# A change to a kernel

A Trainium2 kernel in raw Bass. Each change is traced through the code before it is run; then its result is given, and at the end why.

## The inputs

From the reference program:

~~~python
D_MODEL = 1024
BATCH = 1
SEQ = 256
DEPTH = 2
GRID_W = 64
CTX_LEN = 256
HEAD_DIM = 64
ATTN_HEADS = 8
KV_HEADS = 2
Q_PER_KV = ATTN_HEADS // KV_HEADS
ATTN_WIDTH = ATTN_HEADS * HEAD_DIM
KV_WIDTH = KV_HEADS * HEAD_DIM
WINDOW = 128
BLOCK = 128
FOURIER_GROUPS = 4
FOURIER_GROUP_DIM = 64
FOURIER_WIDTH = FOURIER_GROUPS * FOURIER_GROUP_DIM
CONV_GROUPS = 4
CONV_WIDTH = 256
CONV_TAPS = 3
MIX_WIDTH = ATTN_WIDTH + FOURIER_WIDTH + CONV_WIDTH
PROJ_SIZES = (ATTN_WIDTH, KV_WIDTH, KV_WIDTH, ATTN_WIDTH,
              FOURIER_WIDTH, FOURIER_WIDTH,
              CONV_WIDTH, CONV_WIDTH, CONV_WIDTH, CONV_WIDTH)
PROJ_WIDTH = 2 * ATTN_WIDTH + 2 * KV_WIDTH + 2 * FOURIER_WIDTH + 4 * CONV_WIDTH
ROPE_FREQS = HEAD_DIM // 4
ROPE_BASE = 10000.0
NORM_EPS = 1e-6
N_EVEN = (DEPTH + 1) // 2
N_ODD = DEPTH // 2
N_MOD = 9
D_FF = 2816
EPS = 1e-6
DA_HEADS = 4
DA_HD = 64
DA_VD = 2 * DA_HD
ML_HEADS = 4
ML_QK = 64
ML_V = 128
ML_CONV = 3
GLA_HEADS = 4
GLA_K = 128
CHUNK = 64
def setup_inputs(seed=0):
    out = dict(first_inputs(seed))
    for name, value in second_inputs(seed + 1).items():
        if name != "x":
            out[name + "_2"] = value
    return out
def setup_inputs(seed=0):
    import zlib
    import numpy as np
    out = dict(_drawn_inputs(seed))
    spreads = {}
    factors = {'b_mod': 3.092,
     'sink': 21.561,
     'conv_b': 8.0,
     'mlstm_conv_b_2': 3.831,
     'mlstm_norm_g_2': 3.322}
    for name, (base, spread) in spreads.items():
        noise = np.random.default_rng([zlib.crc32(name.encode()), seed]).standard_normal(out[name].shape)
        drawn = base * np.exp(spread * noise) if base else spread * noise
        out[name] = jnp.asarray(drawn.astype(out[name].dtype))
    for name, factor in factors.items():
        out[name] = (out[name] * factor).astype(out[name].dtype)
    return out
~~~

## The kernel

This version passes the check below. Parts that the changes do not touch are left out, as marked.

~~~python
import math
from contextlib import ExitStack
import numpy as np
import concourse.bass as bass
from concourse import mybir
F32 = mybir.dt.float32
U32 = mybir.dt.uint32
F32R = mybir.dt.float32r
ALU = mybir.AluOpType
ACT = mybir.ActivationFunctionType
AX = mybir.AxisListType
P = 128
D = 1024
KC = D // P
SEQ = 256
CTX = 256
NT = SEQ + CTX
# ... lines 18 to 26 left out
FC = D_FF // P
# ... lines 28 to 39 left out
FH = FC // 2
# ... lines 41 to 51 left out
        axis, half, f = (p % 64) // 32, (p % 32) // 16, p % 16
# ... lines 53 to 94 left out
class Phase:
    def __init__(self, kind, rises, **kw):
        self.kind, self.rises, self.kw, self.start = kind, rises, kw, {}
    def at(self, name, k=0):
        return self.start.get(name, 0) + k
def gemm_rises(n, per, evac, fed, sumsq):
    r = {"unit_done": n * per, "w_hi": n * per - (0 if fed else LEAD)}
    r["w_ready"] = r["w_hi"]
    for j in range(4):
        r[f"bank_free{j}"] = len(range(j // 2, n, 2)) if evac == "tok" else len(range(j, n, 4))
    if evac == "swiglu":
# ... lines 106 to 114 left out
def plan():
    ph = []
    def add(kind, rises, **kw):
        ph.append(Phase(kind, rises, **kw))
    def take(segs):
# ... lines 120 to 124 left out
        return host, {"mod_rows": segs, "mod_cols": segs, "mod_sum0": segs // 2, "mod_sum1": segs // 2, "mod_kept": segs}
    def gemm(w, col0, n, evac, tok=(0, NT), src="h", ks=(KC,), row0=0, fed=True, peel=False, sumsq=None, hper=0, order=tuple(range(KC)), rises=None, **kw):
        per = 2 if evac == "tok" else len(ks)
        r = gemm_rises(n, per, evac, fed, sumsq)
        for name, count in (rises or {}).items():
            r[name] = r.get(name, 0) + count
        host = None
        if hper:
            host, hosted = take(hper * (n // 4))
            r.update(hosted)
        add("gemm", r, hper=hper, host=host, order=order, w=w, col0=col0, n=n, evac=evac, tok=tok, src=src, ks=ks,
            per=per, step=2 if evac == "tok" else 4, row0=row0, fed=fed, peel=peel or not fed, sumsq=sumsq, **kw)
    def squares(nt):
        add("squares", {"sq_ready": KC, "sq_used": KC - 1, "sums_clear": 1}, nt=nt)
    def norm(mode, nt, n=0, **kw):
        r = {"ms_sum": 1, "rms_ready": 1, "diag_ready": nt // SEQ, "rstd_ready": nt // SEQ}
        if mode == "pre":
            r.update({"t_ready": KC, "hi_ready": KC, "h_ready": KC})
        else:
            r["normed"] = KC * (nt // SEQ)
        add("norm", r, mode=mode, nt=nt, n=n, **kw)
    def feed():
        add("feed", {"w_hi": LEAD, "w_ready": LEAD})
    out_rises = {"hi_ready": KC, "h_ready": KC, "w_hi": LEAD, "w_ready": LEAD}
    queue = [dict(block=b, l=l, seg0=0, segs=(3, 9)[b] * D // SEG) for b in range(2) for l in range(DEPTH)]
    def mod(segs):
        m = dict(queue[0])
        queue[0]["seg0"] += segs
        add("mod", {"mod_rows": segs, "mod_cols": segs, "mod_sum0": segs // 2, "mod_sum1": segs // 2,
                    "mod_kept": segs}, host=None, n=segs, **m)
    def modvec(block, l, parts=(0,), which=(0, 1)):
        add("modvec", {"mod_ready": 1}, block=block, l=l, parts=parts, which=which)
    add("setup", {"rows_T": 1, "rows_sb": 1, "s_ready": 2})
    add("load", {"tokens_T": 8, **{f"bank_free{b}": 1 for b in range(8)}})
    squares(NT)
    for l in range(DEPTH):
        both = l < DEPTH - 1
        nt = NT if both else SEQ
        if l == 0:
            mod(2 * D // SEG)
            feed()
            modvec(0, l, (0,))
            add("constants", {"rows_T": 1, "rows_sb": 1})
            norm("pre", NT, block=0, l=l, n=0)
            gemm(("w_in", l), 0, 4, "copy", dst=0, hper=2)
            gemm(("w_in", l), 512, 4, "copy", dst=4, hper=2)
            gemm(("w_in", l), 1024, 6, "copy", dst=8, hper=4)
            add("gates", {"gates_done": 1}, nt=nt)
            gemm(("w_in", l), 1792, 8, "copy", dst=14, fed=False, hper=4)
            modvec(0, 0, (1,))
            modvec(0, 1, (0,))
        else:
            gemm(("w_in", l), 0, 4, "copy", tok=(0, nt), dst=0, extra="post_c",
                 rises={"rstd_ready": 1, "added": 4, "presq": 3, "pre_added": 2})
            gemm(("w_in", l), 768, 4, "copy", tok=(0, nt), dst=6, extra="sum_c", rises={"presq": 1, "ms_sum": 1, "rms_ready": 1, "diag_ready": 1})
            gemm(("w_in", l), 1280, 4, "copy", tok=(0, nt), dst=10, extra="pre_c", norm=(1, 0), first=0, done=(0, 0, 0),
                 rises={"rstd_ready": 1, "t_ready": 8, "hi_ready": 6, "h_ready": 4})
            add("gates", {"gates_done": 1}, nt=nt)
            gemm(("w_in", l), 1792, 4, "copy", tok=(0, nt), dst=14, extra="pre_c", norm=(1, 0), first=4, done=(8, 6, 4),
                 rises={"hi_ready": 2, "h_ready": 4})
            gemm(("w_in", l), 512, 2, "copy", dst=4)
            gemm(("w_in", l), 2304, 4, "copy", tok=(0, nt), dst=18, fed=False)
            modvec(0, 1, (1,))
            modvec(1, 0, (0,), (0,))
        tiles = TT if both else 2
        na, sets = 8 * tiles, tiles // 2
        add("mix1", {"v_T": 1, "v_sb": 1, "k_swapped": 1, "roped": 1, "gates_done": 1, "scores_ready": na, "negmax_ready": na,
                     "probs_raw": na, "probsT_done": na, "probsT_sb": na, "pv_done": na, "sink_args": tiles, "sink_exp": tiles,
                     "att_kept": tiles, "att_T": 4, "att_gated": 4, "dft1": 2 * sets, "dft1_sb": 2 * sets, "dft2": 2, "dft2_sb": 2,
                     "dft3": 2, "dft3_gated": 2, "conv_done": 1, **({} if both else {"ctx2_T": 4, "ctx2_sb": 4}), **out_rises}, l=l, both=both)
        if both:
            gemm(("w_out", l), 0, 4, "post", tok=(0, nt), dst=0, l=l, sumsq="y", hper=4, order=OUT_ORDER, clear=True, adds=4,
                 rises={"sq_used": 4, "sums_clear": 1})
            host, hosted = take(4)
            add("cross", {**hosted, "unit_done": 4, "w_hi": 4, "w_ready": 4, "x_done": 4, **{f"bank_free{b}": 2 for b in range(4)}, "sq_ready": 8, "sq_used": 6,
                          "ms_sum": 3, "rms_ready": 3, "diag_ready": 3, "rstd_ready": 2, "added": 4, "presq": 4, "pre_added": 2, **HALF_H}, l=l, host=host)
        else:
            gemm(("w_out", l), 0, 4, "post", tok=(0, nt), dst=0, l=l, sumsq="y", hper=2, order=OUT_ORDER, clear=True, adds=4, extra="sum_ctx2", norm=(2, 0), first=-3, done=(0, 0, 0),
                 rises={"sq_used": 4, "sums_clear": 1, "ms_sum": 1, "rms_ready": 1, "diag_ready": 1, "rstd_ready": 1, "presq": 4, "pre_added": 2, "t_ready": 2})
            gemm(("w_out", l), 512, 4, "post", tok=(0, nt), dst=4, l=l, sumsq="y", order=OUT_ORDER, clear=False, adds=3, extra="pre_ctx2", norm=(2, 0),
                 first=1, done=(2, 0, 0), rises={"sq_used": 3, "t_ready": 6, "hi_ready": 8, "h_ready": 8})
            add("mask", {})
    for l in range(DEPTH):
        last = l == DEPTH - 1
        if l:
            modvec(1, l, (0, 1, 2))
        def ffn(i, nt, hpers):
            w = ("ffn_w_in_2", l, i)
            if (l, i) == (0, 0):
                add("head", {"unit_done": 4, "w_hi": 4, "w_ready": 4, "c_done": 2, **{f"bank_free{b}": 1 for b in range(4)}, "ms_sum": 2, "rms_ready": 2,
                             "diag_ready": 2, "rstd_ready": 2, "added": 4, "presq": 4, "pre_added": 2, **HALF_H,
                             "sg_half": 4, "gh_hi": 4, "g_half": 2, "g_ready": 2}, w=w)
            else:
                norm("pre", nt, block=1, l=l, n=2 * i)
            for half in range(2):
                if (l, i, half) == (0, 0, 0):
# ... lines 221 to 227 stand in the diff
            ffn(0, NT, (2, 4, 2, 0))
            modvec(1, 0, (1, 2))
        else:
            ffn(0, NT, (0, 0, 0, 0))
# ... lines 232 to 246 stand in the diff
                         "numden": 8, "mem_done": 8, "roots": 2, "rstds": 2, "att_normed": 1, "mem_normed": 4,
                         "att_T": 4, "mem_T": 4, "osig": 1, "mem_gated": 4, **out_rises}, l=l)
            gemm(("even_w_out_2", 0), 0, 8, "resid", l=l, g=1, sumsq="resid")
        else:
            add("presplit", {"small_hi": 1, "small_lo": 1}, l=l)
            gemm(w, 0, 4, "copy", tok=(0, SEQ), dst=0)
            add("decay_gates", {"lr_done": 1, "lr_sb": 1, "z_done": 8, "z_sb": 8})
            gemm(w, 512, 4, "copy", dst=4, decays="k", rises={"la_ln": 1})
            gemm(w, 1024, 2, "tok", dst="vtok", dst0=0, decays=0, rises={"la_ln": 1, "decayed": 4})
            gemm(w, 1536, 2, "tok", dst="vtok", dst0=2, decays=1, rises={"decayed": 4})
            gemm(w, 2048, 8, "copy", tok=(0, SEQ), dst=8, fed=False)
            add("odd", {"cums": 8, "c_exp": 8, "ckd": 8, "ckd_T": 8, "ckd_sb": 8, "st_done": 8, "st_sb": 8, "masked": 1,
                        "x_exp": 8, "e_exp": 1, "x_in": 8, "xkd_T": 8, "xkd_sb": 8, "a_done": 8, "a_sb": 8,
# ... lines 260 to 266 stand in the diff
    for p in ph:
        p.start = dict(total)
        for k, v in p.rises.items():
            total[k] = total.get(k, 0) + v
    return ph, total
def build_program(nc, t, const, out):
    phases, total = plan()
    seen = {}
    with ExitStack() as stack:
        def sb(name, shape, dt=F32):
            return stack.enter_context(nc.sbuf_tensor(name, shape, dt))
        sizes = {"resid": KC * NT, "big": 24 * NT, "hT": KC * NT, "mixT": KC * NT, "vtok": TT * D + TT * ML_HEADS, "stage": STAGE * KC * P,
                 "scr": 2 * RING * KC * P, "modw": 2 * KC * SEG,
                 "wfbd": 4 * P, "svec": 2 * KC * 32}
        base_of = {}
        end = -(-nc.sbuf_base // 32) * 32
        for name, n in sizes.items():
            base_of[name] = end
            end += 4 * n
        sb("stretch", [P, sum(sizes.values())])
        def over(name, base, at, shape, dt=F32):
            return nc.alloc_sbuf_tensor_at(name, shape, dt, offset=base_of[base] + 4 * at)
        resid = over("resid", "resid", 0, [P, KC, NT])
        big = over("big", "big", 0, [P, 24 * NT])
        big3 = big[:, :].rearrange("p (c n) -> p c n", n=NT)
        vtok = over("vtok", "vtok", 0, [P, TT, D])
        vda = over("vda", "vtok", 0, [P, TT, 4, P])
        vm = over("vm", "vtok", TT * 4 * P, [P, TT, 4, P + 1])
        hT = over("hT", "hT", 0, [P, KC, NT])
        mixT = over("mixT", "mixT", 0, [P, KC, NT])
        stage = over("stage", "stage", 0, [P, STAGE, KC, P])
        scr = over("scr", "scr", 0, [P, 2 * RING * KC * P])
        modw = over("modw", "modw", 0, [P, 2, KC, SEG])
        deep = over("deep", "modw", 0, [P, DEEP, KC, P])
        wgate_p = [over(f"wgate_{n}", "big", (20 + 2 * i) * NT, [P, KC, P], F32R) for i, n in enumerate(("hi", "lo"))]
        wlr_p = [over(f"wlr_{n}", at, 0, [P, KC, 64], F32R) for n, at in (("hi", "wfbd"), ("lo", "svec"))]
        h_hi = over("h_hi", "hT", 0, [P, KC, NT], F32R)
        h_lo = over("h_lo", "mixT", 0, [P, KC, NT], F32R)
        g_hi = over("g_hi", "big", 0, [P, 12, NT], F32R)
        g_lo = over("g_lo", "big", 12 * NT, [P, 12, NT], F32R)
        w_hi = over("w_hi", "scr", 0, [P, RING, KC, P], F32R)
        w_lo = over("w_lo", "scr", 4096, [P, RING, KC, P], F32R)
        modb = sb("modb", [P, 2, SEG])
        modr = sb("modr", [P, 2, SEG])
        cst = sb("cst", [P, KEPT_W + CONST_COLS["mmask"][1]])
        rows1 = sb("rows1", [120, P])
        rows2 = sb("rows2", [47, P])
        cols1 = sb("cols1", [P, 120])
        cols2 = sb("cols2", [P, 47])
        svec = over("svec", "svec", 0, [P, 2, KC, 32])
        modT = [sb(f"modT{i}", [P, 24 if i < 2 else 72, 2]) for i in range(4)]
        modA = [sb(f"modA{i}", [P, 2 if i < 2 else 6, KC, 2]) for i in range(4)]
        ps = stack.enter_context(nc.psum_tensor("ps", [P, 8, BANK], F32))
        epsc = sb("epsc", [P, 1])
        work = vtok[:, :, :].rearrange("p a d -> p (a d)")
        sq = work[:, 0:1024].rearrange("p (s n) -> p s n", n=NT)
        sqsum, diag = work[:, 1024:1536], work[:, 1536:2048]
        sg = work[:, 2560:3584].rearrange("p (s n) -> p s n", n=NT)
        gt = work[:, 3584:4096]
        tnorm = work[:, 2560:4096].rearrange("p (s n) -> p s n", n=NT)
        presq = work[:, 2048:4096].rearrange("p (s n) -> p s n", n=NT)
        tn = work[:, 2560:4096].rearrange("p (s n) -> p s n", n=SEQ)
        def rstd_of(v):
            return ps[:, 6 + v, 0:SEQ]
        ones = sb("ones", [P, SEQ])
        wfbd = over("wfbd", "wfbd", 0, [P, 4, P])
        sinkb = sb("sinkb", [P, DEPTH * HEADS])
        nsink = sb("nsink", [P, DEPTH * HEADS])
        dlam = sb("dlam", [P, 4 * HD])
        small = sb("small", [P, 256])
        wgate = sb("wgate", [P, KC, P])
        gateb = sb("gateb", [64, 2])
        wlr = sb("wlr", [P, KC, 64])
        wgla = sb("wgla", [64, GLA_HEADS * P])
        sems = {}
        def S(name):
            if name not in sems:
                sems[name] = stack.enter_context(nc.semaphore(name))
            return sems[name]
        def up(ins, name, times=1, by=1):
            seen[name] = seen.get(name, 0) + times * by
            return ins.then_inc(S(name), by)
        def C(name):
            a, n = CONST_COLS[name]
            a = KEPT_W if name == "wmask" else a
            return cst[:, a:a + n]
        for n in list(total) + ["consts_in", "rows_in", "tokens_in", "zeroed", "eps_set", "dve_chain", "act_chain", "pool_chain", "out_written"]:
            S(n)
        w_full = [S(f"w_full{s}") for s in range(STAGE)]
        deep_full = [S(f"deep_full{s}") for s in range(DEEP)]
        first_deep = next(p.at("unit_done") for p in phases if p.kind == "gemm" and p.at("mod_rows") == total["mod_rows"])
        mod_full = [S(f"mod_full{s}") for s in range(2)]
        ident = C("ident")
        ropeC, ropeS = C("rope")[:, 0:SEQ], C("rope")[:, SEQ:2 * SEQ]
        dftn = C("dftn").rearrange("p (t c n) -> p t c n", t=2, c=2)
        wmask = [C("wmask")[:, 3 * P:7 * P], C("wmask")[:, 0:4 * P]]
        mmask = C("mmask").rearrange("p (d t k) -> p d t k", d=2, t=2)
        gmask = C("gmask").rearrange("p (d k) -> p d k", d=2)
        restart = C("restart").rearrange("p (d k) -> p d k", d=2)
        onesPP = ones[:, 0:P]
        xstage = vtok[:, :, :]
        G_PRE, G_POST, NORM_G, FINAL_G = 32, 48, 64, 112
        CONV_W, CONV_B, MCONV_W, MCONV_B, DIFF_G, ML_G, GLA_G, GLA_B = 0, 12, 16, 28, 32, 33, 37, 39
        SWAP16 = [i ^ 16 for i in range(32)]
        block = stack.enter_context(nc.Block())
        def weight(key):
            w = t[key[0]]
            for i in key[1:]:
                w = w[i]
            return w
        def evacuated(eng, p):
            for b in range(8):
                if p.at(f"bank_free{b}"):
                    eng.wait_ge(S(f"bank_free{b}"), p.at(f"bank_free{b}"))
            for name in ("mod_sum0", "mod_sum1", "mod_kept"):
# ... lines 382 to 395 stand in the diff
            yield 0, 1
            with eng.Fori(1, segs // 2) as i:
                yield i, segs // 2 - 1
        def hosted(p, j, js):
            k = p.kw
            every = k["step"] // k["hper"] if k["hper"] else 0
            return j // every if every and len(js) == k["step"] and j % every == 0 else None
        def arrival(u, i=0, turn=0):
            if u < first_deep:
                return stage[:, u % STAGE], w_full[u % STAGE], i * (16 * turn // STAGE) + (16 * (u // STAGE) + 16), STAGE
            v = u - first_deep
            return deep[:, v % DEEP], deep_full[v % DEEP], i * (16 * turn // DEEP) + (16 * (v // DEEP) + 16), DEEP
        def splits(p, i, j, rounds):
            k = p.kw
            for s in range(k["per"]):
                x = j * k["per"] + s + LEAD
                if rounds > 1 or k["fed"] or i * k["step"] * k["per"] + x < k["n"] * k["per"]:
                    yield x
        def vectors(eng, rows, parts):
            k = 0
            for name, n in parts:
                eng.dma_start(rows[k:k + n, :], t[name]).then_inc(S("rows_in" if rows is rows1 else "consts_in"), 16)
                k += n
        def sp_setup(eng, p):
            vectors(eng, rows1, ROWS1)
            eng.dma_start(ident, const[:, 0:P]).then_inc(S("rows_in"), 16)
            for i, n in enumerate(("x", "ctx")):
                eng.dma_start(xstage[:, 2 * i:2 * i + 2, :], t[n].rearrange("(a p) d -> p a d", p=P)).then_inc(S("tokens_in"), 16)
            eng.wait_ge(S("zeroed"), ZEROED)
            first = next(q for q in phases if q.kind == "mod")
            for x in range(2):
                sp_segment(eng, first, 0, 2, x)
        def act_loads(eng):
            eng.dma_start(cst[:, P:KEPT_W], const[:, P:KEPT_W]).then_inc(S("consts_in"), 16)
            eng.dma_start(C("wmask"), const[:, CONST_COLS["wmask"][0]:]).then_inc(S("consts_in"), 16)
            vectors(eng, rows2, ROWS2)
            eng.dma_start(sinkb[:, :], t["sink"].partition_broadcast(P)).then_inc(S("consts_in"), 16)
            eng.dma_start(dlam[:, :], t["diff_lambda_2"].partition_broadcast(P)).then_inc(S("consts_in"), 16)
            eng.wait_ge(S("zeroed"), ZEROED)
            for g in range(2):
                eng.dma_start(wfbd[64 * g:64 * g + 64, :, 64 * g:64 * g + 64], t["w_fourier"][g]).then_inc(S("consts_in"), 16)
            evw = t["even_w_in_2"][0].rearrange("(k p) n -> p k n", p=P)
            for g in range(2):
                for d in range(2):
                    at = 3072 + 8 * g + 4 * d
                    eng.dma_start(wgate[:, :, 64 * g + 32 * d:64 * g + 32 * d + 4], evw[:, :, at:at + 4],
                                  allow_slow_non_contiguous=True).then_inc(S("consts_in"), 16)
                    eng.dma_start(gateb[32 * d:32 * d + 4, g:g + 1], t["mlstm_gate_b_2"][8 * g + 4 * d:8 * g + 4 * d + 4, :],
                                  allow_slow_non_contiguous=True).then_inc(S("consts_in"), 16)
            odw = t["odd_w_in_2"][0].rearrange("(k p) n -> p k n", p=P)
            for d in range(2):
                eng.dma_start(wlr[:, :, 32 * d:32 * d + 16], odw[:, :, 3072 + 16 * d:3088 + 16 * d]).then_inc(S("consts_in"), 16)
                eng.dma_start(wgla[32 * d:32 * d + 16, :], t["gla_w_gate_2"][d]).then_inc(S("consts_in"), 16)
        ROWS1 = (("c", 8), ("c_ctx", 8), ("c_2", 8), ("c_ctx_2", 8), ("g_pre", 16), ("g_post", 16), ("norm_g_2", 48), ("final_g_2", 8))
        ROWS2 = (("conv_w", 12), ("conv_b", 4), ("mlstm_conv_w_2", 12), ("mlstm_conv_b_2", 4),
                 ("diff_norm_g_2", 1), ("mlstm_norm_g_2", 4), ("gla_norm_g_2", 2), ("gla_b_gate_2", 8))
        CONST_LOADS = 2 + len(ROWS2) + 2 + 2 + 8 + 4
        ZEROED = 6
        def sp_segment(eng, p, i, per_turn, x):
            m = p.kw["host"] or p.kw
            blk, l = m["block"], m["l"]
            w = (t["w_mod"], t["ada_w_2"])[blk][l].rearrange("(k p) n -> p k n", p=P)
            b = (t["b_mod"], t["ada_b_2"])[blk]
            par = x % 2
            cols = bass.ds((i * per_turn + (m["seg0"] + x)) * SEG, SEG)
            before = p.at(f"mod_sum{par}") + x // 2
            if before or not isinstance(i, int):
                eng.wait_ge(S(f"mod_sum{par}"), i * (per_turn // 2) + before)
            eng.dma_start(modw[:, par], w[:, :, cols]).then_inc(mod_full[par], 16)
            eng.dma_start(modb[0:2, par, :], b[l:l + 1, cols].broadcast_to([2, SEG])).then_inc(mod_full[par], 16)
        def sp_mod(eng, p):
            for i, _ in pairs(eng, p.kw["n"]):
                if isinstance(i, int):
                    continue
                for x in range(2):
                    sp_segment(eng, p, i, 2, x)
        def sp_mask(eng, p):
            eng.wait_ge(S("negmax_ready"), p.at("negmax_ready"))
            a, n = CONST_COLS["mmask"]
            eng.dma_start(C("mmask"), const[:, a:a + n]).then_inc(S("consts_in"), 16)
        def sp_four(eng, p, w, cols, segments=False):
            w3 = w.rearrange("(k p) n -> p k n", p=P)
            for n, col in enumerate(cols):
                u = p.at("unit_done", n)
                slot, full, _, again = arrival(u)
                eng.wait_ge(S("w_ready"), u - again + 1)
                eng.dma_start(slot[:, :, :], w3[:, 0:KC, col:col + P]).then_inc(full, 16)
# ... lines 483 to 492 left out
        def sp_gemm(eng, p):
            k = p.kw
            w, ks, u0, per, step = weight(k["w"]), k["ks"], p.at("unit_done"), k["per"], k["step"]
            w3 = w.rearrange("(k p) n -> p k n", p=P)
            if u0 == first_deep:
                eng.wait_ge(S("mod_rows"), total["mod_rows"])
            for i, js, _ in turns(eng, k["n"], step):
                for j in js:
                    for s in range(per):
                        u = u0 + j * per + s
                        slot, full, _, again = arrival(u)
                        if u >= STAGE:
                            eng.wait_ge(S("w_ready"), i * (step * per) + (u - again + 1))
                        rows = slice(k["row0"], k["row0"] + KC)
                        if k["evac"] == "swiglu":
                            col = i * (2 * P) + (k["col0"] + (j // 2) * P + (j % 2) * D_FF)
                        elif k["evac"] == "tok":
                            col = i * (4 * P) + (k["col0"] + (2 * j + s) * P)
                        else:
                            col = i * (4 * P) + (k["col0"] + j * P)
                            first = k["row0"] + sum(ks[:s])
                            rows = slice(first, first + ks[s])
                        eng.dma_start(slot[:, 0:rows.stop - rows.start, :], w3[:, rows, bass.ds(col, P)]).then_inc(full, 16)
                    x = hosted(p, j, js)
                    if x is not None:
                        sp_segment(eng, p, i, k["hper"], x)
# ... lines 519 to 541 left out
        def pe_rows(eng, p, i, per_turn, x, rounds):
            m = p.kw["host"] or p.kw
            par = x % 2
            eng.wait_ge(mod_full[par], i * (16 * per_turn) + (16 * p.at("mod_rows") + 32 * (x // 2) + 32))
# ... lines 546 to 550 left out
            up(last, "mod_rows", rounds)
# ... lines 552 to 606 left out
        def pe_cross(eng, p):
            u0 = p.at("unit_done")
            w_part, x_part = {"hi": w_hi, "lo": w_lo}, {"hi": h_hi, "lo": h_lo}
            for half in range(2):
                cols = slice(half * SEQ, (half + 1) * SEQ)
                for k in range(4):
# ... lines 613 to 626 left out
                    up(last, "unit_done" if half else "x_done")
# ... lines 628 to 632 left out
        def pe_head(eng, p):
            u0 = p.at("unit_done")
            w_part, x_part = {"hi": w_hi, "lo": w_lo}, {"hi": h_hi, "lo": h_lo}
            for half in (1, 0):
                cols = slice(half * SEQ, (half + 1) * SEQ)
                for q in range(2):
# ... lines 639 to 655 left out
                    up(last, "c_done") if half else up(last, "unit_done", by=2)
# ... lines 657 to 674 left out
        def pe_gemm(eng, p):
            k = p.kw
            a, b = k["tok"]
            ks, u0, per, step, evac = k["ks"], p.at("unit_done"), k["per"], k["step"], k["evac"]
            w_part = {"hi": w_hi, "lo": w_lo}
            x_part = {"hi": h_hi, "lo": h_lo} if k["src"] == "h" else {"hi": g_hi, "lo": g_lo}
            x_ready, x_chunks = ("h_ready", KC) if k["src"] == "h" else ("g_ready", FH)
            def weights(i, u):
                eng.wait_ge(S("w_ready"), i * (step * per) + (u + 1))
# ... lines 684 to 691 left out
            def product(i, j, rounds):
                for s, kc in enumerate(ks):
# ... lines 694 to 697 left out
                    for n in range(kc):
                        c = order[n] if per == 1 else n
                        x = sum(ks[:s]) + c
                        if j == 0:
                            operand(sum(ks[:s]) + n)
                        last = chunk(j, u, c, x, s + n == 0, s == per - 1 and n == kc - 1)
                    up(last, "unit_done", rounds)
            def product_pair(i, rounds):
# ... lines 706 to 708 left out
                for n, x in enumerate(order):
                    operand(n)
                    for j in range(2):
                        last = chunk(j, u0 + j, x, x, n == 0, n == KC - 1)
                        if n == KC - 1:
                            up(last, "unit_done", rounds)
            def token_pair(i, j, rounds):
# ... lines 716 to 727 left out
                up(last, "unit_done", rounds, by=2)
            for i, js, rounds in turns(eng, k["n"], step):
                paired = evac != "tok" and per == 1 and len(js) >= 2
                for j in js:
                    x = hosted(p, j, js)
                    if x is not None:
                        pe_rows(eng, p, i, k["hper"], x, rounds)
                    if evac == "tok":
# ... lines 736 to 741 left out
                    if x is not None:
                        pe_cols(eng, p, i, k["hper"], x, rounds)
# ... lines 744 to 809 left out
        def act_cross(eng, p):
            l, u0, used = p.kw["l"], p.at("unit_done"), p.at("sq_used")
            def keep(half, k):
                cols = slice(half * SEQ, (half + 1) * SEQ)
                eng.wait_ge(S("unit_done"), u0 + k + 1) if half else eng.wait_ge(S("x_done"), p.at("x_done", k + 1))
# ... lines 815 to 844 left out
        def act_head(eng, p):
            u0 = p.at("unit_done")
# ... lines 847 to 855 left out
            def gate(half, q):
                cols, bank = slice(half * SEQ, (half + 1) * SEQ), 2 * q + 1 - half
                eng.wait_ge(S("c_done"), p.at("c_done", q + 1)) if half else eng.wait_ge(S("unit_done"), u0 + 2 * q + 2)
# ... lines 859 to 881 left out
        def act_split(eng, u, i=0, turn=0, rounds=1):
            slot, full, arrived, _ = arrival(u, i, turn)
            eng.wait_ge(full, arrived)
            if u >= RING:
                eng.wait_ge(S("unit_done"), i * turn + (u - RING + 1))
            up(act(w_hi[:, u % RING], slot, ACT.Copy), "w_hi", rounds)
        def act_feed(eng, p, units=range(LEAD)):
            for s in units:
                act_split(eng, p.at("unit_done") + s)
        def act_high(p, c, x, nt, **kw):
            up(act(h_hi[:, c, 0:nt], x, ACT.Copy, **kw), "hi_ready")
        def act_presplit(eng, p):
            if p.kw["l"]:
                eng.wait_ge(S("mod_rows"), p.at("mod_rows"))
            w, parts = (wlr, wlr_p) if p.kw["l"] else (wgate, wgate_p)
            eng.wait_ge(S("unit_done"), p.at("unit_done"))
# ... lines 898 to 902 left out
        def act_gemm(eng, p):
            k = p.kw
            a, b = k["tok"]
            n = b - a
            u0, per, step, evac = p.at("unit_done"), k["per"], k["step"], k["evac"]
            turn = per * step
            if p.at("decayed"):
                eng.wait_ge(S("decayed"), p.at("decayed"))
            for i, js, rounds in turns(eng, k["n"], step, peel=k["peel"]):
                for j in js:
# ... lines 913 to 923 left out
                    if evac == "swiglu" and j % 2 == 0:
                        eng.wait_ge(S("unit_done"), i * turn + (u0 + j + 1))
                        eng.wait_ge(S(f"bank_free{j + 1}"), p.at(f"bank_free{j + 1}") + i)
                        up(act(sg[:, j // 2, 0:n], ps[:, j, 0:n], ACT.Silu), f"bank_free{j}", rounds)
                    elif evac == "tok":
                        eng.wait_ge(S("unit_done"), i * turn + (u0 + 2 * j + 2))
                        up(act(tok_dst(k, i, j, 0), tok_out(j, 0), ACT.Copy), f"bank_free{2 * j}", rounds)
                    elif evac == "copy" and j % 2 and not k["sumsq"]:
                        eng.wait_ge(S("unit_done"), i * turn + (u0 + j + 1))
                        up(act(gemm_dst(k, i, j, n), ps[:, j, 0:n], ACT.Copy), f"bank_free{j}", rounds)
                    if evac == "post":
                        eng.wait_ge(S("unit_done"), u0 + j + 1)
                        act_square(eng, p, ps[:, j, 0:n], i, j, rounds)
                        for v in range(n // SEQ):
                            last = act_post_half(eng, p, k["l"], j, k["dst"] + j, v)
# ... lines 939 to 947 left out
        def tok_dst(k, i, j, half):
            tiles = slice(2 * half, 2 * half + 2)
            if k["dst"] == "vtok":
                return vtok[:, tiles, bass.ds(i * (2 * SEQ) + (k["dst0"] + j) * SEQ, SEQ)].rearrange("p a (g n) -> p a g n", n=P)
            return {"vda": vda, "vm": vm}[k["dst"]][:, tiles, 2 * j:2 * j + 2, 0:P]
        def gemm_dst(k, i, j, n):
            return big[:, bass.ds(i * (4 * NT) + (k["dst"] + j) * NT, n)]
# ... lines 955 to 982 left out
        def dve_rows(eng, p, i, per_turn, x, rounds):
            par = x % 2
            eng.wait_ge(S("mod_rows"), i * per_turn + (p.at("mod_rows") + x + 1))
# ... lines 986 to 1089 left out
        def dve_cross(eng, p):
            l, u0 = p.kw["l"], p.at("unit_done")
# ... lines 1092 to 1108 left out
        def dve_head(eng, p):
            u0 = p.at("unit_done")
# ... lines 1111 to 1121 left out
            def gated(half, q):
                cols, bank, n = slice(half * SEQ, (half + 1) * SEQ), 2 * q + 1 - half, 2 * (1 - half) + q + 1
                eng.wait_ge(S("sg_half"), p.at("sg_half", n))
                if half == 0:
                    eng.wait_ge(S("unit_done"), u0 + 2 * q + 2)
# ... lines 1127 to 1168 left out
        def dve_feed(eng, p, units=range(LEAD)):
            for s in units:
                dve_split(eng, p.at("unit_done") + s)
# ... lines 1172 to 1178 left out
        def dve_gemm(eng, p):
            k = p.kw
            a, b = k["tok"]
            n = b - a
            u0, per, step, evac = p.at("unit_done"), k["per"], k["step"], k["evac"]
            turn = per * step
            def evacuate(i, j, rounds):
                if evac == "post" or evac in ("copy", "swiglu") and (j % 2) != (evac == "swiglu"):
                    return
                eng.wait_ge(S("unit_done"), i * turn + (u0 + j * per + per))
                if evac == "swiglu":
# ... lines 1190 to 1192 left out
                    cols = bass.ds(i * (2 * NT) + (k["dst"] + j // 2) * NT, n)
# ... lines 1194 to 1207 left out
                elif evac == "tok":
# ... lines 1209 to 1211 left out
            for i, js, rounds in turns(eng, k["n"], step, peel=k["peel"]):
                for j in js:
                    seg = hosted(p, j, js)
                    if seg is not None:
                        dve_rows(eng, p, i, k["hper"], seg, rounds)
# ... lines 1217 to 1224 left out
                    if seg is not None:
                        dve_cols(eng, p, i, k["hper"], seg, rounds)
                    if "extra" in k:
                        dve_extra(eng, p, j)
        def pool_sums(eng, p, n, items, step):
# ... lines 1230 to 1233 left out
            for i, js, rounds in turns(eng, items - 1, step):
                for j in js:
                    eng.wait_ge(S("sq_ready"), i * step + (p.at("sq_ready") + j + 1))
                    if p.at("sq_used") + j:
                        eng.wait_ge(S("sq_used"), i * step + (p.at("sq_used") + j))
# ... lines 1239 to 1263 left out
        def pool_gemm(eng, p):
            k = p.kw
            if k["evac"] == "post":
                n = k["tok"][1] - k["tok"][0]
                if k.get("extra") == "sum_ctx2":
                    pool_pairs(eng, p)
                if k["clear"]:
                    eng.wait_ge(S("unit_done"), p.at("unit_done", 1))
# ... lines 1272 to 1278 left out
            elif p.kw["sumsq"]:
                eng.wait_ge(S("unit_done"), p.at("unit_done", 1))
                pool_sums(eng, p, p.kw["tok"][1] - p.kw["tok"][0], p.kw["n"], 4)
# ... lines 1282 to 1561 left out
        def pe_even(eng, p):
# ... lines 1563 to 1628 left out
            def memory(j):
                h, d = j // 2, j % 2
                diagonal, full, across = decay_parts(j)
# ... lines 1632 to 1636 left out
                for r in range(2):
                    for a in range(2):
                        terms = [(diagonal[:, r, a, :], 2 * r + a)]
                        if a != d:
                            terms.append((full[:, r, :], 2 * r + d))
# ... lines 1642 to 1671 left out
        def act_even(eng, p):
# ... lines 1673 to 1720 left out
            for j in range(8):
# ... lines 1722 to 1725 left out
                diagonal, full, across = decay_parts(j)
# ... lines 1727 to 1730 left out
                for r in range(2):
                    for a in range(2):
                        act(diagonal[:, r, a, :], dargs[:, j % 3, r, a, :], ACT.Exp, bias=a_of(2 * r + a))
                    act(full[:, r, :], mrow[:, r, 1 - d, :], ACT.Exp, bias=a_of(2 * r + d), scale=-1.0)
# ... lines 1735 to 1765 left out
        def dve_rows_of_gates(eng, p):
# ... lines 1767 to 1773 left out
            def scan(dst, data, op0, op1, first):
                fw, bw = slice(0, 32), slice(32, 64)
                V.tensor_tensor_scan(dst[fw, SEQ:NT], first(fw, SEQ, NT), data[fw, SEQ:NT], 0.0, op0, op1)
                link(V.tensor_tensor_scan(dst[bw, SEQ:NT][:, ::-1], first(bw, SEQ, NT)[:, ::-1], data[bw, SEQ:NT][:, ::-1], 0.0, op0, op1))
                V.tensor_tensor_scan(dst[fw, 0:SEQ], first(fw, 0, SEQ), data[fw, 0:SEQ], dst[fw, NT - 1:NT], op0, op1)
                link(V.tensor_tensor_scan(dst[bw, 0:SEQ][:, ::-1], first(bw, 0, SEQ)[:, ::-1], data[bw, 0:SEQ][:, ::-1], dst[bw, SEQ:SEQ + 1], op0, op1))
# ... lines 1780 to 1783 left out
        def dve_even(eng, p):
# ... lines 1785 to 1823 left out
            def weighted(j):
                eng.wait_ge(S("decay"), p.at("decay", j + 1))
                eng.wait_ge(S("qk_done"), p.at("qk_done", j // 2 + 1))
                diagonal, full, across = decay_parts(j)
                qk = ps[:, 0:2, :].rearrange("p r (b q) -> p r b q", q=P)
                V.tensor_tensor(diagonal, diagonal, qk[:, :, 0::3, :], ALU.mult)
                V.tensor_tensor(full, full, qk[:, :, 1 + j % 2, :], ALU.mult)
# ... lines 1831 to 2085 left out
        def run(eng, stages):
            for p in phases:
                if p.kind in stages:
                    stages[p.kind](eng, p)
        @block.gpsimd
        def _(eng):
            run(eng, {"cross": pool_cross, "head": pool_head, "squares": pool_squares, "gemm": pool_gemm, "mix1": pool_mix1, "even": pool_even, "odd": pool_odd})
        @block.sync
        def _(eng):
            run(eng, {"setup": sp_setup, "mask": sp_mask, "cross": sp_cross, "head": sp_head, "mod": sp_mod, "gemm": sp_gemm, "store": sp_store})
        @block.tensor
        def _(eng):
            run(eng, {"setup": pe_setup, "cross": pe_cross, "head": pe_head, "constants": pe_constants, "load": pe_load, "mod": pe_mod, "norm": pe_norm, "gemm": pe_gemm,
                      "mix1": pe_mix1, "rows": pe_rows_of_gates, "decay_gates": pe_decay_gates, "even": pe_even, "odd": pe_odd, "store": pe_store})
        @block.scalar
        def _(eng):
            run(eng, {"setup": act_setup, "cross": act_cross, "head": act_head, "load": act_load, "squares": act_squares, "feed": act_feed, "presplit": act_presplit, "gates": act_gates, "rows": act_rows_of_gates, "decay_gates": act_decay_gates, "norm": act_norm, "gemm": act_gemm,
                      "mix1": act_mix1, "even": act_even, "odd": act_odd, "store": act_store})
        @block.vector
        def _(eng):
            run(eng, {"setup": dve_setup, "cross": dve_cross, "head": dve_head, "constants": dve_constants, "load": dve_load, "feed": dve_feed, "presplit": dve_presplit, "rotary": dve_rotary, "rows": dve_rows_of_gates, "decay_gates": dve_decay_gates, "mod": dve_mod, "modvec": dve_modvec, "norm": dve_norm,
                      "gemm": dve_gemm, "mix1": dve_mix1, "even": dve_even, "odd": dve_odd, "store": dve_store})
    for name, n in total.items():
# ... lines 2109 to 2135 left out
def kernel(**inputs):
# ... lines 2137 to 2140 left out
    for name in INPUTS:
        a = np.ascontiguousarray(inputs[name])
        arrays[f"in_{name}"] = a
        aps[name] = nc.dram_tensor(f"in_{name}", a.shape, mybir.dt.from_np(a.dtype), kind="ExternalInput").ap()
    arrays["in_const"] = np.ascontiguousarray(np.concatenate(list(CONST.values()), axis=1))
    const = nc.dram_tensor("in_const", (P, CONST_W), F32, kind="ExternalInput").ap()
    out = nc.dram_tensor("out_0", (1, SEQ, D), F32, kind="ExternalOutput").ap()
# ... lines 2148 to 2150 left out
~~~

## The check

Each version is built for the chip and then run in the instruction-level simulator with its race detector on. The run must end, and the outputs must be finite and agree with the reference within bounds. A version can fail by a data race, a semaphore race, a deadlock, NaN or inf, wrong values, a read of memory that it has not written, or a refusal by the build. The simulator fills memory that was never written with NaN and refuses most reads of bytes that still belong to an earlier tile.

## Change 1, to the kernel above

~~~diff
--- before.py
+++ after.py
@@ -221,7 +221,7 @@
                     gemm(w, 2 * P, 2 * FH - 4, "swiglu", tok=(0, nt), dst=2, hper=hpers[0])
                     modvec(1, 0, (0,), (1,))
                 else:
-                    gemm(w, half * FH * P, 2 * FH, "swiglu", tok=(0, nt), dst=0, hper=hpers[2 * half])
+                    gemm(w, half * FH * P, 2 * FH, "swiglu", tok=(0, nt), dst=0, hper=hpers[2 * half], peel=i and half)
                 gemm(("ffn_w_out_2", l, i), 0, KC, "resid", tok=(0, nt), src="g", ks=(6, 5), row0=half * FH, l=l, g=2 * i,
                      sumsq="resid" if half else None, fed=not (last and i and half), peel=i and half, hper=hpers[2 * half + 1])
         if l == 0:
@@ -232,15 +232,15 @@
         norm("pre", NT, block=1, l=l, n=1)
         w = ("even_w_in_2", 0) if l == 0 else ("odd_w_in_2", 0)
         if l == 0:
-            gemm(w, 0, 8, "copy", dst=0)
+            gemm(w, 0, 8, "copy", dst=0, hper=2)
             add("rotary", {"roped2": 1, "lam_e": 1}, half=0)
             gemm(w, 1024, 2, "tok", dst="vda")
             add("rotary", {"roped2": 1}, half=1)
-            gemm(w, 1536, 4, "copy", dst=8)
+            gemm(w, 1536, 4, "copy", dst=8, hper=2)
             add("presplit", {"small_hi": 1, "small_lo": 1, "lam_ready": 1}, l=l)
             gemm(w, 2048, 2, "tok", dst="vm")
             add("rows", {"gate_rows": 1, "gate_bias": 1, "gate_ln": 1, "rows_ready": 1})
-            gemm(w, 2560, 4, "copy", dst=12, fed=False)
+            gemm(w, 2560, 4, "copy", dst=12, fed=False, hper=2)
             add("even", {"scores_ready": 32, "negmax_ready": 16, "probs_raw": 32, "probs_ready": 16, "probsT_done": 16, "probsT_sb": 16,
                          "pv_done": 16, "att_evac": 16, "att_sq": 16, "conv_lin": 1, "conv_silu": 1, "ones_set": 1,
                          "acol_T": 1, "acol_sb": 1, "ecol_sb": 1, "bcast": 8, "args": 8, "decay": 8, "qk_done": 4, "weighted": 8,
@@ -260,7 +260,7 @@
                         "u_done": 24, "u_sb": 24, "o_done": 4, "r_silu": 1, "o_sq": 8, "o_roots": 1, "o_normed": 4, "o_T": 4,
                         "o_gated": 8, **out_rises}, l=l)
             gemm(("odd_w_out_2", 0), 0, 8, "resid", tok=(0, SEQ), l=l, g=1, sumsq="resid")
-        ffn(1, SEQ if last else NT, (0, 0, 0, 0) if last else (2, 4, 2, 4))
+        ffn(1, SEQ if last else NT, (0, 0, 0, 0) if last else (2, 4, 2, 0))
     norm("final", SEQ)
     add("store", {"out_T": 4, "out_sb": 4})
     total = {}
@@ -382,14 +382,15 @@
                 if p.at(name):
                     eng.wait_ge(S(name), p.at(name))
         def turns(eng, n, step, peel=False):
-            full = n // step
-            if peel and n % step == 0:
-                full -= 1
+            full = n // step - (1 if peel else 0)
             if full > 1:
                 with eng.Fori(0, full) as i:
                     yield i, range(step), full
             elif full == 1:
                 yield 0, range(step), 1
+            if peel:
+                yield full, range(step), 1
+                full += 1
             if n - full * step:
                 yield full, range(n - full * step), 1
         def pairs(eng, segs):
~~~

### Trace

1. The diff, hunk by hunk.
 - `ffn`: swiglu gemms with `i` and `half` both 1 get `peel` (n = 22, step 4, banks 0-3).
 - Even projection: three copy gemms (n = 8, 4, 4) get `hper=2`. They touch `modw`, `modb`, `modr`, `mod_rows`, `mod_cols`, `mod_sum0/1`, `mod_kept` and `mod_full`.
 - `ffn(1, ...)` at l = 0: the last hosting number goes from 4 to 0. `first_deep` depends on it.
 - `turns`: a peel now takes one full trip even when a remainder follows.

2. Do the hosted segments still cover the queue? The layouts imply `SEG` = 256, since four per 1024 makes 12 segments for block 0 and 36 for block 1. The opening takes are 8 + 2 + 2 = 12, then 4 + 8 = 12. Block 1, l = 0 takes 4 + 4 + 2, then 8 + 8 + 10 + 0, which is 36. Block 1, l = 1 took 10 + 8 + 10 + 8 = 36 before. Now it takes 4 + 2 + 2 = 8 in the even projection, then 10 + 8 + 10 = 28, again 36. No take crosses a queue entry, and the total is unchanged. `modvec(1, l, (0, 1, 2))` for l = 1 still comes after all of them.

3. Do the parity counts hold? Every new take is even. `sp_segment` waits for `mod_sum{par}` at `p.at(...) + x // 2`, plus `i * (per_turn // 2)`. For n = 8, hper 2: trip 0 has x = 0 at j = 0 and x = 1 at j = 2, and trip 1 adds 1 to each parity. `pe_rows` waits for `16 * p.at("mod_rows") + 32 * (x // 2) + 32`, plus 32 per trip. Each parity gets two DMAs of 16 per segment, so the sum is 32 per own segment. Both agree. Waiting for the full 32 also means both DMAs landed, as the Trainium skill's DMA page requires (only the full count says all data landed).

4. Trips of the new `turns`.
 - n = 22, step 4, peel: full = 5 - 1 = 4. Trips 0..3 are in the loop, trip 4 is yielded alone with four js, full becomes 5, and trip 5 has two js. Units are 16 + 4 + 2 = 22.
 - n = 8, peel: trip 0, then trip 1, as before.
 - n = 4, peel: full = 0, trip 0 with `range(4)`, then nothing. The old code gave the same trip through its remainder.
 No printed peeled gemm has n below step, so a negative full does not arise. Without peel the function is identical.

5. Do SP and PE, which call `turns` without peel, still agree with ACT and DVE? For n = 22 SP and PE run trips 0..4 in the loop, then trip 5. Hosting needs `len(js) == k["step"]`. It is true for the peeled trip 4 on ACT and DVE, and for looped trip 4 on SP and PE. Hosted segments are therefore 2 × 5 = 10 on SP, PE and DVE. DVE waits for `mod_rows` at `4 * 2 + at + x + 1` in trip 4, which PE's trip 4 reaches. The increment totals are 4 + 1 rounds. This closes.

6. `first_deep` moves. It is the `unit_done` start of the first gemm whose `mod_rows` start equals the total. Previously that was the first gemm of the l = 1 ffn. Now the swiglu gemm of (0, 1, half 1) takes the last 10 segments, so the `resid` gemm after it is first. Does a loop look across that border with a single base? `splits` yields `x = j * per + s + LEAD`, and `arrival` selects `stage` or `deep` from the unit. The ring is 4 deep (`w_lo` begins at 4096 = 4 × 1024), so a working lead is at most 4. The last looped trip of the swiglu is trip 3, units 12..15, looking at most to 19, below 22. Trip 4 looks at most to 23, and trip 5 beyond; both have Python integers. Unpeeled, a looped trip 4 could have crossed 22. The peel covers that case.

7. How does the split call treat an integer trip? The lines that call `act_split` from the gemm are left out. The old `resid` with `peel=i and half` was in exactly this position: trip 1, four js, rounds 1, looking over the border. Trip 4 has the same form, and the old swiglu remainder at trip 5 already used integer trips for column addresses. Nothing printed distinguishes a remainder trip from a peeled one beyond the hosting length.

8. Is `deep` free when SP fills it? `deep` lies over `modw`, 4 slots of 1024 floats in 4096. `if u0 == first_deep` makes SP wait for `mod_rows` at its total before the first deep DMA. `up(last, "mod_rows", rounds)` is on the last of PE's row matmuls, and the TensorE page states that matmuls complete in order, so `modw` has been read. The later `resid` hosts nothing, so no segment load follows into `modw`. In the `resid` gemm, turn = 8: `16 * 8 // 4` = 32 per trip per slot, two fills each. The units all lie on the deep side, and the slot base `v % 4` repeats per 8.

9. Can that wait make a cycle? Local unit 22 needs all `mod_rows`. The last row product is hosted at j = 2 of trip 4, before unit 18 on PE. It needs its modw segment, issued by SP within the swiglu gemm before SP reaches the wait, and the evacuation of the earlier mod row. ACT first asks for unit 22 no earlier than j = 2 of trip 4 with lead 4. By then units up to 17 have their evacuations or do not depend on that split, and weights for 18 were split earlier. DVE takes hosted x = 0 at j = 0, also before. PE therefore passes row x = 1 without unit 22. SP is released and the chain moves. With a smaller lead the margin is larger.

10. Do the even gemms collide with mod banks or scratch? Copy gemms use banks 0-3. The same form, hosted copy gemms after a pre norm, and a hosted `fed=False` gemm, is in block 0. Between them stand rotary, presplit, rows and then even. `evacuated` waits for `mod_sum0`, `mod_sum1` and `mod_kept` besides bank frees, but whether `pe_rows_of_gates` and `pe_even` call it is left out. `modT` is indexed per block and layer, so writes for (1, 1) miss the vectors in use at (1, 0). `svec` is overwritten only by the l = 1 `wlr_lo` split, which waits for `mod_rows`. The l = 0 split uses `big`. Whether hidden scratch shares `modw`, `modb` or `modr` cannot be read here, and no printed line shows it.

11. Is a store or load left half initialised by dropping the last hosting? `hper=0` gives `host` None, and `hosted` returns None before division. `modvec` at l = 1 waits on counts that total the same.

12. Weighing: segment totals, parities, trips and the deep border all agree. The riskiest new access is the `resid` weights' DMA into `deep` over `modw`, closed by the `mod_rows` wait at `first_deep`, with the peel keeping split look-ahead static. What remains is hidden scratch or a hidden missing mod wait in the even phases. The forecast is a pass.

Verdict before the run: it passes the check (chance of passing: 82 in 100).

### Result

The version read memory that it had not written, or went out of bounds.

~~~text
RuntimeError: Attempt to read data for sbuf tensor deep_59 (id: 17) accessed memory that's potentially conflicting with
  - modw_58 (line 288, 
~~~

## Trying a fix

The message, cut after modw_58's line number, reports a read through deep_59 of bytes that may still belong to modw_58. Ending the hosting with `ffn(1, ...)`'s `(2, 4, 2, 0)` moves `first_deep` to the `resid` gemm with `ks=(6, 5)`. `sp_gemm` then loads `slot[:, 0:6]` or `slot[:, 0:5]`, but `act_split` copies the whole slot of `KC` = 8 chunks, and `dve_split` likely reads it whole too. Chunks 6 and 7, or 5 to 7, still hold `modw` bytes. No wait helps. `stage` was filled whole earlier, and `deep` formerly opened with a whole-slot swiglu gemm. The first fill of each deep slot must be whole. Testing `ks` in `first_deep` supplies that for every reader and keeps the moved segments; narrowing reads would need the hidden `dve_split`.

~~~diff
--- before.py
+++ after.py
@@ -355,5 +355,5 @@
         w_full = [S(f"w_full{s}") for s in range(STAGE)]
         deep_full = [S(f"deep_full{s}") for s in range(DEEP)]
-        first_deep = next(p.at("unit_done") for p in phases if p.kind == "gemm" and p.at("mod_rows") == total["mod_rows"])
+        first_deep = next(p.at("unit_done") for p in phases if p.kind == "gemm" and p.kw["ks"] == (KC,) and p.at("mod_rows") == total["mod_rows"])
         mod_full = [S(f"mod_full{s}") for s in range(2)]
         ident = C("ident")
~~~

The first deep unit becomes the first swiglu unit of the l = 1 ffn, the border that the passing kernel used. Its first four units write all eight chunks of all four slots, so later short loads leave only older weights behind. The preceding `resid` is peeled and crosses the border with integer trips as before. No semaphore count or space total changes. What remains is a fault of the moved segments, or of the new `turns` peel, that the first one hid. Chance of passing: 90 in 100.

The patched version passed the check.

The run bears out the missing whole first fill; the patch cures that for the simulator and was not run on a chip. The try's "No semaphore count or space total changes" is wrong on counts: against the failing version, 16 `resid` loads move from `deep_full` to `w_full`. The patch gives up the earlier opening of `deep`, and the new swiglu peel, not tested alone, no longer guards a border. The extent of `dve_split` stays a guess.

## Why change 1 failed

The deciding rule is the check's refusal to read bytes that still belong to another tile. Before the change, the last hosted segments sat in the second `resid` itself, so the first gemm past them was the l = 1 swiglu with the default `ks=(KC,)`.

A chip would likely be unharmed, though this was not run. SP waits for all `mod_rows`, so the tail holds finished modulation weights, and for `per == 2` the product takes `c = n` with n in `range(kc)`: the tail is copied but not multiplied.

The trace in hindsight. Step 8 went wrong. It asked "Is `deep` free when SP fills it?" and closed on `modw` having been read. It assumed without checking that a DMA fills what the split later reads. The question left open was who wrote each byte under `deep`.

Step 7 found the peeled trip to have the form of the old `resid` look-ahead. That holds for the trip but not for the unit looked at: formerly a full tile, now a short one. Step 6 saw `first_deep` move to `resid` but never compared its tile shape, and step 12 repeated step 8's closure.

The segment counts of step 2 and the trips of step 4 recount correctly. The hidden scratch and mod waits that step 12 feared in the even phases did no harm in the patched version's run, which kept the segments there.

To carry over. When a change moves the first user of a buffer laid over another, compare the extent its DMA writes with the extent its reader copies. A first tile that is short leaves bytes under the old name, even when a semaphore shows the old data is finished with.
